# A change to a kernel

A Trainium2 kernel in raw Bass. Each change is traced through the code before it is run; then its result is given, and at the end why.

## The inputs

From the reference program:

~~~python
D_MODEL = 1024
BATCH = 1
SEQ = 1024
DEPTH = 1
CHUNK = 64
QUERY_BLOCK = 128
FOX_HEAD_DIM = 64
N_FOX_HEADS = (D_MODEL // 2) // FOX_HEAD_DIM
D_FOX = N_FOX_HEADS * FOX_HEAD_DIM
GDN_HEAD_DIM = 128
N_GDN_HEADS = (D_MODEL // 2) // GDN_HEAD_DIM
D_GDN = N_GDN_HEADS * GDN_HEAD_DIM
D_MIX = D_FOX + D_GDN
CONV_K = 4
D_FF = 4 * D_MODEL
EPS = 1e-6
PROJ_SIZES = (D_FOX, D_FOX, D_FOX, N_FOX_HEADS, D_GDN, D_GDN, D_GDN, N_GDN_HEADS, N_GDN_HEADS, D_GDN)
D_PROJ = sum(PROJ_SIZES)
kernel_name = "fox_gdn_hymba_sandwich_block"
_drawn_inputs = setup_inputs
def setup_inputs(seed: int = 0) -> dict:
    key = jax.random.key(seed)
    ks = jax.random.split(key, 16)
    f32 = jnp.float32
    def gain(k, n):
        return 1.0 + 0.1 * jax.random.normal(k, (n,), f32)
    x = jax.random.normal(ks[0], (BATCH, SEQ, D_MODEL), f32)
    pre_mix_norm = gain(ks[1], D_MODEL)
    w_in = jax.random.normal(ks[2], (D_MODEL, D_PROJ), f32) * D_MODEL ** -0.5
    fox_f_bias = 3.0 + 0.5 * jax.random.normal(ks[3], (N_FOX_HEADS,), f32)
    fox_out_norm = gain(ks[4], FOX_HEAD_DIM)
    gdn_conv_w = jax.random.normal(ks[5], (CONV_K, 3 * D_GDN), f32) * CONV_K ** -0.5
    gdn_a_log = jnp.log(jax.random.uniform(ks[6], (N_GDN_HEADS,), f32, 1.0, 16.0))
    dt = jnp.exp(jax.random.uniform(ks[7], (N_GDN_HEADS,), f32, np.log(1e-3), np.log(1e-1)))
    gdn_dt_bias = dt + jnp.log(-jnp.expm1(-dt))
    gdn_out_norm = gain(ks[8], GDN_HEAD_DIM)
    w_out = jax.random.normal(ks[9], (D_MIX, D_MODEL), f32) * D_MIX ** -0.5
    post_mix_norm = gain(ks[10], D_MODEL)
    pre_mlp_norm = gain(ks[11], D_MODEL)
    w_up = jax.random.normal(ks[12], (D_MODEL, D_FF), f32) * D_MODEL ** -0.5
    w_down = jax.random.normal(ks[13], (D_FF, D_MODEL), f32) * D_FF ** -0.5
    post_mlp_norm = gain(ks[14], D_MODEL)
    return {"x": x, "pre_mix_norm": pre_mix_norm, "w_in": w_in, "fox_f_bias": fox_f_bias,
            "fox_out_norm": fox_out_norm, "gdn_conv_w": gdn_conv_w, "gdn_a_log": gdn_a_log,
            "gdn_dt_bias": gdn_dt_bias, "gdn_out_norm": gdn_out_norm, "w_out": w_out,
            "post_mix_norm": post_mix_norm, "pre_mlp_norm": pre_mlp_norm, "w_up": w_up,
            "w_down": w_down, "post_mlp_norm": post_mlp_norm}
def setup_inputs(seed=0):
    import zlib
    import numpy as np
    out = dict(_drawn_inputs(seed))
    spreads = {}
    factors = {}
    for name, (base, spread) in spreads.items():
        noise = np.random.default_rng([zlib.crc32(name.encode()), seed]).standard_normal(out[name].shape)
        drawn = base * np.exp(spread * noise) if base else spread * noise
        out[name] = __import__('jax').numpy.asarray(drawn.astype(out[name].dtype))
    for name, factor in factors.items():
        out[name] = (out[name] * factor).astype(out[name].dtype)
    return out
~~~

## The kernel

This version passes the check below. Parts that the changes do not touch are left out, as marked.

~~~python
# ... lines 1 to 4 stand in the diff
F32R = mybir.dt.float32r
BF16 = mybir.dt.bfloat16
ALU = mybir.AluOpType
ACT = mybir.ActivationFunctionType
AX_X = mybir.AxisListType.X
P = 128
SEQ = 1024
D = 1024
# ... lines 13 to 19 left out
FOX_HEADS, FOX_DIM = 8, 64
GDN_HEADS, GDN_DIM = 4, 128
D_GDN = GDN_HEADS * GDN_DIM
D_FOX = FOX_HEADS * FOX_DIM
TAPS = 4
# ... lines 25 to 27 left out
FQ, FK, FV, FF = 0, D_FOX, 2 * D_FOX, 3 * D_FOX
GQ = FF + FOX_HEADS
GK, GV = GQ + D_GDN, GQ + 2 * D_GDN
GB = GQ + 3 * D_GDN
GA = GB + GDN_HEADS
GZ = GA + GDN_HEADS
# ... lines 34 to 39 left out
PAIR_KINDS = [("FV", 0), ("GZ", 0), ("GQ", 0), ("FQ", 0), ("GK", 0), ("FK", 0), ("GV", 0),
              ("FV", 2), ("GQ", 2), ("GZ", 2), ("GK", 2), ("FQ", 2), ("GV", 2), ("FK", 2)]
NPAIR = len(PAIR_KINDS)
CONV_KIND = {"GQ": 0, "GK": 1, "GV": 2}
def pair_is_conv(f):
    return PAIR_KINDS[f][0] in CONV_KIND
CONV_PAIRS = [f for f in range(NPAIR) if pair_is_conv(f)]
PAIR_OF = {(kind, h + side): f for f, (kind, h) in enumerate(PAIR_KINDS) for side in range(2)}
ROW_CUM, ROW_BETA, ROW_G, ROW_REST = 0, 32, 64, 96
BETA, MINUS_G, G_EXP, G_REST = range(4)
HT = NT // 2
IDENT, DECAY_MASK, LEVEL_MASK = 0, 1, 2
# ... lines 52 to 68 left out
ACT_READS = ("fv", "z", "knT", "qnT", "qdT", "kbT", "X", "W")
# ... lines 70 to 77 left out
PHASE, LAST_PHASE, FOX_START = 90.0, 34.0, 8.0
PLAN = {"pe": [], "act": [], "dve": [], "pool": [], "sp": []}
def at(engine, time, *item):
    PLAN[engine].append((time, item))
def plan_prep(p):
    steps = ([("fv", g, 0) for g in range(2)] if p == 0 else []) + HEAD_PREP
    names = [(p,) + s for s in steps] + [(p + 1, "fv", g, 0) for g in range(2) if p + 1 < GDN_HEADS]
    for n, name in enumerate(names):
        t = p * PHASE + (n + 0.5) * PHASE / len(names)
        h, what, g, lev = name
        at("pe", t, "fill", name)
        if what in ("k", "q"):
            at("act", t + 0.7, "square", name)
            at("dve", t + 1.4, "mean", name)
            at("pool", t + 1.9, "power", name)
            at("dve", t + 3.2, "scale", name)
# ... lines 94 to 104 stand in the diff
            at("pool", t + 1.5, "level", (h, g, 0))
# ... lines 106 to 110 left out
        if what in ("v", "z", "k", "q", "fv") and g == 1 and h + 1 < GDN_HEADS:
# ... lines 112 to 140 left out
def plan_fox():
    total, share = sum(fox_weight(i) for i in range(NFT)), 0.87
    starts, done = [], 0.0
    for i in range(NFT + 2):
        part = done / total
# ... lines 146 to 153 stand in the diff
        n, qb = divmod(i, NT)
        at("pool", b - 3.0, "queries", i)
        at("pe", b, "scores", i)
        at("dve", b + 0.6 + 0.07 * nk, "max", i)
        at("act", b + 1.6 + 0.2 * nk, "exp", i)
# ... lines 159 to 188 left out
ORDER = {engine: [item for _, item in sorted(items, key=lambda x: x[0])] for engine, items in PLAN.items()}
def numbered_of(engine, *kinds):
    return numbered([item for item in ORDER[engine] if item[0] in kinds])
FILLS = [item[1] for item in ORDER["pe"] if item[0] == "fill"]
FILL = numbered(FILLS)
# ... lines 194 to 203 left out
def norms_of(t):
    return max(count for (_, (_, tile)), count in NORM.items() if tile == t)
IN_PRE = 2
IN_BEFORE = [(0, 1), (1, 1), (0, 2), (1, 2)]
def in_turns(f):
    return (6, 7, 5, 4, 3) if f < IN_PRE else (1, 6, 7, 5, 2, 4, 3)
# ... lines 210 to 216 stand in the diff
        return ("A", "X", "B", "A")[IN_BEFORE.index((f, i))]
    return {1: "A", 2: "B"}.get(i, i)
IN_RING_BEFORE, _user = {}, {}
for _n in IN_SPLIT_ORDER:
    IN_RING_BEFORE[_n] = _user.get(in_ring_of(*_n))
    _user[in_ring_of(*_n)] = _n
def in_splits_after(f, i):
    if f + 1 == NPAIR:
        return ()
    count, target = IN_SPLIT[(0, 3)], 0
    for g in range(f + 1):
        for j in in_turns(g):
            count = max(count, target)
# ... lines 230 to 236 left out
CONV_SHARE = ((0, 2), (2, 4), (4, 6), (6, 8), (8, 10), (10, 11), (11, 12))
def conv_count(f, done):
    return len(CONV_OPS) * CONV_PAIRS.index(f) + done
def stores_of(f):
    return 32 * (f // 2 + 1)
# ... lines 242 to 245 left out
def build(nc, x, pre_mix_norm, w_in, fox_f_bias, fox_out_norm, gdn_conv_w, gdn_a_log,
# ... lines 247 to 253 left out
    with ExitStack() as ctx:
# ... lines 255 to 257 left out
        def banks(first, count=1):
            return ps[:, first * 512:(first + count) * 512]
        def placed(name, at, shape, dt=F32):
            return nc.alloc_sbuf_tensor_at(name, shape, dt, offset=at)
# ... lines 262 to 264 left out
        ident = const[:, IDENT, :]
        gates_all = placed("gates_all", 143616, [P, 4, GDN_HEADS, NT])
        conv_all = placed("conv_all", 144128, [P, TAPS * 3 * GDN_HEADS])
# ... lines 268 to 280 left out
        conv_rows = placed("conv_rows", 146880, [TAPS * 3 * GDN_HEADS, P])
# ... lines 282 to 288 left out
        gate_y = placed("gate_y", 131328, [P, SEQ])
        gate_u = placed("gate_u", 110848, [P, SEQ])
        gate_rows = gate_u
# ... lines 292 to 316 left out
        kk_raw = placed("kk_raw", 24704, [P, SEQ])
# ... lines 318 to 320 left out
        kd = [placed(f"kd{s}", at, [P, NT, P]) for s, at in enumerate(SET_AT)]
        qdT = [placed(f"qdT{s}", at + 4096, [P, NT, P]) for s, at in enumerate(SET_AT)]
        a_t = [placed(f"a_t{s}", at + 8192, [P, NT, P]) for s, at in enumerate(SET_AT)]
        w_all = [placed(f"w_all{s}", at + 12288, [P, NT, P]) for s, at in enumerate(SET_AT)]
# ... lines 325 to 330 stand in the diff
        probs_t = [placed(f"probs_t{s}", 135296 + 2048 * s, [P, 4, P]) for s in range(2)]
        q_hi = [placed(f"q_hi{s}", 139392 + 512 * s, [P, P], F32R) for s in range(2)]
        q_lo = [placed(f"q_lo{s}", 140416 + 512 * s, [P, P], F32R) for s in range(2)]
        state = placed("state", 141440, [P, P])
        v_new = placed("v_new", 141952, [P, P])
# ... lines 336 to 349 left out
# ... lines 350 to 356 stand in the diff
# ... lines 357 to 369 left out
        turned_ps = banks(4)
        fills = [banks(1), banks(2), banks(3)]
        scan_ps, fox_s, fox_t, fox_o = banks(0), banks(4, 2), banks(6), banks(7)
# ... lines 373 to 382 left out
        def conv_tap(f, s, tap):
# ... lines 384 to 389 stand in the diff
# ... lines 390 to 395 left out
        params_loaded = sem("params_loaded")
# ... lines 397 to 416 left out
        gate_act = sem("gate_act")
        gate_dve = sem("gate_dve")
        gate_turned = sem("gate_turned")
        conv_ready = sem("conv_ready")
        gates_copied = sem("gates_copied")
        gates_exp = sem("gates_exp")
        stored = sem("stored")
# ... lines 424 to 426 left out
        i_s_ready = sem("i_s_ready")
        i_hi_ready = sem("i_hi_ready")
        i_lo_ready = sem("i_lo_ready")
        i_done = sem("i_done")
        i_p1_copied = sem("i_p1_copied")
        i_c11_copied = sem("i_c11_copied")
        i_step = sem("i_step")
# ... lines 434 to 436 left out
        proj_stored = [sem(f"proj_stored{s}") for s in range(2)]
# ... lines 438 to 444 left out
        filled = sem("filled")
# ... lines 446 to 448 left out
        scan_v = sem("scan_v")
# ... lines 450 to 453 left out
        k_hi_ready = sem("k_hi_ready")
        k_lo_ready = sem("k_lo_ready")
# ... lines 456 to 463 left out
        fox_pv = sem("fox_pv")
# ... lines 465 to 468 left out
        tail_mean = sem("tail_mean")
# ... lines 470 to 474 left out
        def after(eng, f, i):
            eng.wait_ge(i_done, IN_UP[(f, i)])
# ... lines 477 to 479 left out
        PARAM_LOADS = 9
# ... lines 481 to 484 left out
        for _f in range(NPAIR):
# ... lines 486 to 499 left out
        def i_s_count(f, i):
            return 4 * f + I_S_ORDER.index(i) + 1
# ... lines 502 to 585 left out
        o_square = sem("o_square")
# ... lines 587 to 634 left out
        UP, SPLIT = numbered(UP_ORDER), numbered(SPLIT_ORDER)
# ... lines 636 to 722 left out
        def _(sp):
# ... lines 724 to 731 left out
            def load_i_top(f):
                sp.dma_start(i_top[f % 2][:, :, :], i_columns(f, 0)).then_inc(top_loaded[f % 2], 16)
            def load_i_bot(f):
                sp.dma_start(i_bot[f % 2][:, :, :], i_columns(f, 1)).then_inc(bot_loaded[f % 2], 16)
# ... lines 736 to 765 left out
            def store_pair(f):
                kind, h = PAIR_KINDS[f]
                for s in range(2):
                    if kind == "FV" or kind == "FK":
                        sp.wait_ge(i_step, in_c(f, "c12"))
                        sp.wait_ge(i_c11_copied, f + 1)
                        src = side(f, s)[:, HALO:HALO + SEQ]
                    else:
# ... lines 774 to 794 stand in the diff
                wait_projected(sp, "G" + kind.upper(), h)
                dst = c_raw[kind] if h else c_first[kind]
                sp.dma_start(dst[:, :], proj_dram[h, KIND_ROW["G" + kind.upper()], :, :]).then_inc(c_loaded[kind], 16)
            def load_v_fox(h):
                if h >= 1:
                    sp.wait_ge(filled, FILL[(h - 1, "fv", 1, 0)])
                wait_projected(sp, "FV", h)
                sp.dma_start((v_fox if h else v_fox_first)[:, :], proj_dram[h, KIND_ROW["FV"], :, :]).then_inc(v_fox_loaded, 16)
# ... lines 803 to 833 left out
            def load_w_out(c):
# ... lines 835 to 837 left out
# ... lines 838 to 862 stand in the diff
# ... lines 863 to 865 left out
                elif what == "fv":
# ... lines 867 to 986 left out
        def _(act):
# ... lines 988 to 1025 left out
            def p1_out(f):
                after(act, f, 1)
                if f >= 3:
                    act.wait_ge(i_step, in_c(f - 3, "u2"))
                elif f == 2:
                    act.wait_ge(gate_dve, 4)
                    act.wait_ge(gate_act, 5)
                nc.scalar.activation(i_p1[f % 3][:, :], i_bank(f, "a"), ACT.Copy).then_inc(i_p1_copied, 1)
# ... lines 1034 to 1041 left out
            def c11_out(f):
                after(act, f, 2)
                side_free(f)
                nc.scalar.activation(o_top[f % 2][:, tokens(0)], i_bank(f, "a"), ACT.Copy).then_inc(i_c11_copied, 1)
# ... lines 1046 to 1114 left out
            def gates(n):
# ... lines 1116 to 1118 left out
                elif n == 1:
                    act.wait_ge(gate_act, 1)
                    nc.scalar.activation(gate_u[:, :], gate_u[:, :], ACT.Exp, scale=-1.0).then_inc(gate_act, 1)
                elif n == 2:
                    nc.scalar.activation(row_a[:, 1:2], row_a[:, 0:1], ACT.Exp).then_inc(gate_act, 1)
                    act.wait_ge(gate_act, 2)
                    nc.scalar.activation(gate_u[:, :], gate_u[:, :], ACT.Ln, bias=1.0).then_inc(gate_act, 1)
            def gates_out(half):
                act.wait_ge(gate_turned, 2 + half)
# ... lines 1128 to 1168 stand in the diff
                    act.wait_ge(state_ready, (p - 1) * (NCHUNK + 1))
                last = decay[:, :, :].rearrange("p t d -> p (t d)")[:, CHUNK - 1::CHUNK]
                nc.scalar.activation(g_last[p % 2][:, :], last, ACT.Exp).then_inc(act_prep, 1)
            def decay_out(p):
                act.wait_ge(pool_prep, POOL_PREP[("decay", p)])
                for t in range(NT):
                    done = nc.scalar.activation(decay[:, t, :], decay[:, t, :], ACT.Exp, bias=gates_all[:, MINUS_G, p, t:t + 1])
                done.then_inc(act_prep, 1)
# ... lines 1177 to 1182 stand in the diff
                nc.scalar.activation((kn if what == "k" else qn)[:, :, :], bank4(FILL[name] - 1), ACT.Square).then_inc(act_prep, 1)
            def read(name):
                p, what, g, _ = name
                s, four = p % 2, slice(4 * g, 4 * g + 4)
# ... lines 1187 to 1192 stand in the diff
                    act.wait_ge(fox_pv, last_chunk(16 * (p - 1) - 1) + 1)
                nc.scalar.activation(dst, bank4(FILL[name] - 1), ACT.Copy).then_inc(act_prep, 1)
            def p_chunk(i, c):
                n = FOX_CHUNK[(i, c)]
                nb = min(4, FOX_TILES[i][2] + 1 - 4 * c)
                act.wait_ge(fox_turned, n + 1)
                if n >= 2:
                    act.wait_ge(fox_pv, n - 1)
                nc.scalar.activation(probs_t[0][:, 0:nb, :], fox_t[:, 0:nb * P].rearrange("p (t d) -> p t d", t=nb), ACT.Copy).then_inc(pt_act, 1)
            def fox_exps(i):
# ... lines 1203 to 1205 left out
                if n >= 2 and qb % HT == 0:
                    act.wait_ge(tail_mean, MEAN[("fox", n - 2, qb // HT)])
                nc.scalar.activation(probs[i % 2][:, 0:nk], probs[i % 2][:, 0:nk], ACT.Exp, bias=row_min[:, i % 2:i % 2 + 1], scale=-1.0,
                                     accum_out=row_sum[:, n % 2, qb:qb + 1]).then_inc(fox_exp, 1)
# ... lines 1210 to 1215 stand in the diff
                nc.scalar.activation(sq_fox[:, :], fox_o[:, 0:FOX_DIM], ACT.Square, accum_out=fox_ss[:, hh, qb:qb + 1]).then_inc(fox_read, 1)
            def o_out(h, c):
                n = h * NCHUNK + c
                act.wait_ge(state_ready, h * (NCHUNK + 1) + c + 2)
                nc.scalar.activation(mixed_gdn(c // HT, h)[:, c % HT, :], scan_ps[:, 2 * P:3 * P], ACT.Copy).then_inc(o_read, 1)
            def gdn_square(h, c):
# ... lines 1222 to 1229 left out
            def w_hi_part(c):
                act.wait_ge(group_loaded[NT + c], 16)
                if c == 0:
# ... lines 1233 to 1262 stand in the diff
                if t >= 2:
                    act.wait_ge(out_done, t - 1)
                nc.scalar.activation(m_hi[t % 2][:, :, :], mixed_banks(t).rearrange("p (k m) -> p k m", k=KT), ACT.Copy).then_inc(m_hi_ready, 1)
# ... lines 1266 to 1460 left out
        def _(dve):
# ... lines 1462 to 1474 left out
            def i_lo(f, i):
                r = in_ring_of(f, i)
                dve.wait_ge(i_hi_ready, IN_SPLIT[(f, i)])
                nc.vector.tensor_tensor(i_ring_lo[r][:, :, :], i_weights(f, i), i_ring_hi[r][:, :, :].bitcast(F32), ALU.subtract).then_inc(i_lo_ready, 1)
# ... lines 1479 to 1550 left out
            def gates_out(half):
                dve.wait_ge(gate_turned, 2 + half)
                cols = slice(half * HT, (half + 1) * HT)
                nc.vector.tensor_copy(gates_all[:, BETA, :, cols], turned_gates(ROW_BETA)).then_inc(gates_copied, 1)
                nc.vector.tensor_scalar(gates_all[:, MINUS_G, :, cols], turned_gates(ROW_G), -1.0, None, ALU.mult).then_inc(gates_copied, 1)
            def c_out(f, i):
# ... lines 1557 to 1579 left out
            def conv(f, a, b):
                for op in range(a, b):
# ... lines 1582 to 1585 left out
                    if tap > 1:
# ... lines 1587 to 1613 stand in the diff
                dve.wait_ge(act_prep, ACT_PREP[("square", name)])
                nc.vector.tensor_reduce(sums[:, which, :], tile[:, :, :], AX_X, ALU.add).then_inc(norm_sum, 1)
                dve.wait_ge(norm_sum, NORM_SUM[("mean", name)])
                nc.vector.tensor_scalar(means[:, which, :], sums[:, which, :], EPS, None, ALU.add).then_inc(dve_prep, 1)
            def norm_scale(name):
                p, what, g, _ = name
                which, tile = (0, kn) if what == "k" else (1, qn)
                dve.wait_ge(pool_prep, POOL_PREP[("power", name)])
                nc.vector.scalar_tensor_tensor(out=tile[:, :, :], in0=bank4(FILL[name] - 1), scalar=1.0 if what == "k" else GDN_DIM ** -0.5,
                                               in1=wide(powers[:, which, :], P), op0=ALU.mult, op1=ALU.mult).then_inc(dve_prep, 1)
            def k_beta(name):
                p, _, g, _ = name
# ... lines 1626 to 1631 stand in the diff
                s, four = p % 2, slice(4 * g, 4 * g + 4)
# ... lines 1633 to 1638 stand in the diff
                    dst = n_low[:, g, :, :] if what == "N" else a_t[s][:, four, :]
                    nc.vector.tensor_tensor(dst, src, decay[:, four, :], ALU.mult).then_inc(dve_prep, 1)
                elif what == "M0":
                    nc.vector.tensor_tensor(t_inv[:, g, :, :], stacked(ident, 4), src, ALU.subtract).then_inc(dve_prep, 1)
                elif what == "TX":
                    nc.vector.tensor_tensor(t_inv[:, g, :, :], t_inv[:, g, :, :], src, ALU.subtract).then_inc(dve_prep, 1)
# ... lines 1645 to 1650 left out
            def p_chunk(i, c):
                n = FOX_CHUNK[(i, c)]
                nb = min(4, FOX_TILES[i][2] + 1 - 4 * c)
                dve.wait_ge(fox_turned, n + 1)
                if n >= 2:
                    dve.wait_ge(fox_pv, n - 1)
                nc.vector.tensor_copy(probs_t[1][:, 0:nb, :], fox_t[:, 0:nb * P].rearrange("p (t d) -> p t d", t=nb)).then_inc(pt_dve, 1)
            def fox_scores(i):
# ... lines 1659 to 1667 left out
            def scan_v_new(h, c):
                dve.wait_ge(scan_v, h * NCHUNK + c + 1)
                nc.vector.tensor_tensor(v_new[:, :], u_all[h % 2][:, c, :], scan_ps[:, 0:P], ALU.subtract).then_inc(v_new_ready, 1)
            def scan_state(h, c):
                dve.wait_ge(scan_done, h * NCHUNK + c + 1)
                dve.wait_ge(state_ready, h * (NCHUNK + 1) + c + 1)
                nc.vector.scalar_tensor_tensor(out=state[:, :], in0=state[:, :], scalar=g_last[h % 2][:, c:c + 1],
                                               in1=scan_ps[:, P:2 * P], op0=ALU.mult, op1=ALU.add).then_inc(state_ready, 1)
            def state_zero(h):
                if h >= 1:
                    dve.wait_ge(state_ready, h * (NCHUNK + 1))
                nc.vector.memset(state[:, :], 0.0).then_inc(state_ready, 1)
            def mean(tail):
# ... lines 1681 to 1691 left out
            def fox_norm(n, qb):
# ... lines 1693 to 1698 left out
            def gdn_norm(h, c):
                dve.wait_ge(tail_power, TAIL[("gdn", h, c // HT)])
                dve.wait_ge(z_normed, h + 1)
# ... lines 1702 to 1735 stand in the diff
                nc.vector.tensor_tensor(m_lo[t % 2][:, :, :], mixed_banks(t).rearrange("p (k m) -> p k m", k=KT), m_hi[t % 2][:, :, :].bitcast(F32),
                                        ALU.subtract).then_inc(m_lo_ready, 1)
            def h2_lo_part(t):
                dve.wait_ge(h2_raw_ready, t + 1)
                cols = slice(t * P, (t + 1) * P)
                nc.vector.tensor_tensor(ba_lo[:, :, cols], banks(6, 2).rearrange("p (k m) -> p k m", k=KT), ba_hi[:, :, cols].bitcast(F32),
                                        ALU.subtract).then_inc(h2_lo_ready, 1)
# ... lines 1743 to 2149 left out
        def _(pe):
# ... lines 2151 to 2203 left out
            def turn_gates(half):
# ... lines 2205 to 2224 left out
            in_up(1, 2)
            pe.wait_ge(gate_w_lo_ready, 1)
            pe.wait_ge(x_lo, NT - 1)
            left = [(0, i_ba_hi[:, 0:HK, :], i_ba_lo[:, 0:HK, :]), (HK, i_ba_hi[:, HK:KT, :], i_ba_lo[:, HK:KT, :])]
# ... lines 2229 to 2244 stand in the diff
                last.then_inc(filled, 1)
            def four_turned(f, src):
                for i in range(4):
                    last = nc.tensor.transpose(bank(f)[:, i * P:(i + 1) * P], src(i), ident)
                last.then_inc(filled, 1)
            def prep(name):
# ... lines 2251 to 2258 left out
                f = FILL[name] - 1
# ... lines 2260 to 2267 stand in the diff
                        pe.wait_ge(v_fox_loaded, 16 * (p + 1))
# ... lines 2269 to 2319 left out
            def scores(i):
                n, qb = i // NT, i % NT
                pe.wait_ge(q_ready, i + 1)
                if qb == 0:
# ... lines 2324 to 2336 stand in the diff
                pe.wait_ge(pt_act if n % 2 == 0 else pt_dve, n // 2 + 1)
            def turn(i, c):
# ... lines 2339 to 2346 left out
            def times_v(i, c):
# ... lines 2348 to 2358 left out
            def scan_first(h, c):
# ... lines 2360 to 2363 left out
                if c == 0:
                    pe.wait_ge(act_prep, ACT_PREP[("read", (h, "W", 1, 0))])
                    pe.wait_ge(dve_prep, DVE_PREP[("read", (h, "U", 1, 0))])
                nc.tensor.matmul(scan_ps[:, 0:P], w_all[s][:, c, :], state[:, :], start=True, stop=True).then_inc(scan_v, 1)
            def scan_second(h, c):
                s = h % 2
                pe.wait_ge(v_new_ready, h * NCHUNK + c + 1)
# ... lines 2371 to 2390 stand in the diff
# ... lines 2391 to 2545 left out
    args.append(nc.dram_tensor("gate_dram", (FOX_HEADS + GDN_HEADS, SEQ), F32, kind="Internal").ap())
# ... lines 2547 to 2550 left out
~~~

## The check

Each version is built for the chip and then run in the instruction-level simulator with its race detector on. The run must end, and the outputs must be finite and agree with the reference within bounds. A version can fail by a data race, a semaphore race, a deadlock, NaN or inf, wrong values, a read of memory that it has not written, or a refusal by the build. The simulator fills memory that was never written with NaN and refuses most reads of bytes that still belong to an earlier tile.

## Change 1, to the kernel above

~~~diff
--- before.py
+++ after.py
@@ -1,4 +1,5 @@
 from contextlib import ExitStack
+import itertools
 import concourse.bass as bass
 from concourse import mybir
 F32 = mybir.dt.float32
@@ -94,11 +95,11 @@
             if what == "k":
                 at("dve", t + 3.9, "kb", name)
         else:
-            at("act" if what in ACT_READS else "dve", t + 0.7, "read", name)
+            at("act" if what in ACT_READS else "dve", t + (2.6 if (h, what, g) == (0, "v", 0) else 0.7), "read", name)
         if what == "k" and g == 0:
-            at("act", t + 0.1, "gl", h)
-            at("pool", t + 0.2, "decay", h)
-            at("act", t + 5.0, "decay", h)
+            at("act", t + (3.7 if h == 0 else 0.1), "gl", h)
+            at("pool", t + (4.9 if h == 0 else 0.2), "decay", h)
+            at("act", t + (5.8 if h == 0 else 5.0), "decay", h)
         if what in ("knT", "kbT", "qnT"):
             at("pool", t + 0.8, {"knT": "kd", "kbT": "kbg", "qnT": "qd"}[what], name)
         elif what == "N":
@@ -146,8 +147,8 @@
         starts.append(FOX_START + part / share * (GDN_HEADS * PHASE - FOX_START) if part < share
                       else GDN_HEADS * PHASE + (part - share) / (1 - share) * LAST_PHASE)
         done += fox_weight(i) if i < NFT else 2.5
-    at("act", FOX_START - 4.0, "k_hi", 0)
-    at("dve", FOX_START - 2.6, "k_lo", 0)
+    at("act", 0.0, "k_hi", 0)
+    at("dve", 0.0, "k_lo", 0)
     for i in range(NFT):
         b, nxt, end = starts[i], starts[i + 1], starts[i + 2]
         nk = FOX_TILES[i][2] + 1
@@ -210,7 +211,7 @@
 IN_SPLIT_ORDER, IN_UP_ORDER = list(IN_BEFORE), list(IN_BEFORE)
 for _f in range(NPAIR):
     IN_SPLIT_ORDER += [(_f, i) for i in in_turns(_f)]
-    IN_UP_ORDER += [(_f, i) for i in ((1, 6, 2, 7, 5, 4, 3) if _f == NPAIR - 1 else in_turns(_f))]
+    IN_UP_ORDER += [(_f, i) for i in ((1, 6, 5, 7, 2, 4, 3) if _f == NPAIR - 1 else in_turns(_f))]
 IN_UP, IN_SPLIT = numbered(IN_UP_ORDER), numbered(IN_SPLIT_ORDER)
 def in_ring_of(f, i):
     if (f, i) in IN_BEFORE:
@@ -325,6 +326,7 @@
         u_all = [placed(f"u_all{s}", at + 16384, [P, NT, P]) for s, at in enumerate(SET_AT)]
         z_tok = [placed(f"z_tok{s}", at + 20480, [P, NT, P]) for s, at in enumerate(SET_AT)]
         mixed_half = [placed(f"mixed_half{s}", at, [P, HT, D]) for s, at in enumerate((94336, 147392))]
+        k_first = placed("k_first", 159680, [P, SEQ], F32R)
         k_split = [placed(f"k_split{s}", 110720 + 4096 * s, [P, SEQ], F32R) for s in range(2)]
         cum_row = [placed(f"cum_row{s}", at, [P, SEQ]) for s, at in enumerate((123008, 118912))]
         probs = [placed(f"probs{s}", 127104 + 4096 * s, [P, SEQ]) for s in range(2)]
@@ -350,7 +352,7 @@
         wait_holder = placed("wait_holder", 146272, [P, 1])
         c_raw = {"z": placed("c_raw_z", 163776, [P, SEQ]), "v": placed("c_raw_v", 167872, [P, SEQ]),
                  "k": placed("c_raw_k", 180160, [P, SEQ]), "q": placed("c_raw_q", 184256, [P, SEQ])}
-        c_first = {"z": c_raw["z"], "v": c_raw["v"], "k": placed("c_first_k", 20608, [P, SEQ]), "q": placed("c_first_q", 73856, [P, SEQ])}
+        c_first = {"z": c_raw["z"], "v": placed("c_first_v", 147392, [P, SEQ]), "k": placed("c_first_k", 20608, [P, SEQ]), "q": c_raw["q"]}
         v_fox_first = placed("v_fox_first", 28800, [P, SEQ])
         v_fox = placed("v_fox", 171968, [P, SEQ])
         decay = placed("decay", 176064, [P, NT, P])
@@ -384,6 +386,8 @@
             kind, h = PAIR_KINDS[f]
             col = (tap * 3 + CONV_KIND[kind]) * GDN_HEADS + h + s
             return conv_all[:, col:col + 1]
+        def k_parts(n):
+            return k_split[n % 2] if n else k_first
         def mixed_fox(half, h):
             return mixed_half[half][:, :, h * P:(h + 1) * P]
         def mixed_gdn(half, h):
@@ -774,21 +778,6 @@
                         sp.wait_ge(post_done, POST[(f, s)])
                         src = conv_y[s][:, :] if pair_is_conv(f) else side(f, s)[:, HALO:HALO + SEQ]
                     sp.dma_start(proj_dram[h + s, KIND_ROW[kind], :, :], src).then_inc(proj_stored[f % 2], 16)
-            for f in range(NPAIR):
-                if f + 2 < NPAIR:
-                    sp.wait_ge(i_s_ready, i_s_count(f, 3))
-                    sp.wait_ge(i_lo_ready, IN_SPLIT[(f, 4)])
-                    load_i_top(f + 2)
-                    load_i_bot(f + 2)
-                if f >= 2 and pair_is_conv(f - 2):
-                    store_pair(f - 2)
-                if f >= 1 and not pair_is_conv(f - 1):
-                    store_pair(f - 1)
-                if f == 2:
-                    sp.wait_ge(gate_dve, 5)
-                    sp.dma_start(gate_dram[0:FOX_HEADS, :], gate_rows[ROW_CUM:ROW_CUM + FOX_HEADS, :]).then_inc(stored, 16)
-                    sp.dma_start(gate_dram[FOX_HEADS:FOX_HEADS + GDN_HEADS, :], gate_rows[ROW_G:ROW_G + GDN_HEADS, :]).then_inc(stored, 16)
-            sp.wait_ge(stored, 32)
             def load_c(kind, h):
                 if h >= 1:
                     sp.wait_ge(filled, FILL[(h - 1, kind, 1, 0)])
@@ -838,25 +827,43 @@
                 if c >= 7:
                     sp.wait_ge(w_out_lo, c - 6)
                 sp.dma_start(w_out_raw[c % 7][:, :, :], w_out_k[:, :, c * P:(c + 1) * P]).then_inc(group_loaded[NT + c], 16)
+            for f in range(NPAIR):
+                if f + 2 < NPAIR:
+                    sp.wait_ge(i_s_ready, i_s_count(f, 3))
+                    sp.wait_ge(i_lo_ready, IN_SPLIT[(f, 4)])
+                    load_i_top(f + 2)
+                    load_i_bot(f + 2)
+                if f == NPAIR - 1:
+                    sp.wait_ge(i_s_ready, i_s_count(f - 1, 3))
+                    sp.wait_ge(i_lo_ready, IN_SPLIT[(f - 1, 4)])
+                    load_c("k", 0)
+                    load_v_fox(0)
+                if f >= 2 and pair_is_conv(f - 2):
+                    store_pair(f - 2)
+                if f >= 1 and not pair_is_conv(f - 1):
+                    store_pair(f - 1)
+                if f == 2:
+                    sp.wait_ge(gate_dve, 5)
+                    sp.dma_start(gate_dram[0:FOX_HEADS, :], gate_rows[ROW_CUM:ROW_CUM + FOX_HEADS, :]).then_inc(stored, 16)
+                    sp.dma_start(gate_dram[FOX_HEADS:FOX_HEADS + GDN_HEADS, :], gate_rows[ROW_G:ROW_G + GDN_HEADS, :]).then_inc(stored, 16)
+            sp.wait_ge(stored, 32)
             sp.wait_ge(i_lo_ready, len(IN_SPLIT_ORDER))
             sp.wait_ge(i_s_ready, 4 * NPAIR)
-            load_c("k", 0)
             load_kk(0)
-            load_v_fox(0)
             after(sp, NPAIR - 1, 1)
             load_q2(0)
             after(sp, NPAIR - 1, 6)
+            load_c("v", 0)
             load_cum(0)
-            after(sp, NPAIR - 1, 2)
+            after(sp, NPAIR - 1, 5)
             load_c("q", 0)
             after(sp, NPAIR - 1, 7)
             load_g_row(0)
             store_pair(NPAIR - 2)
-            load_c("v", 0)
+            load_c("z", 0)
             store_pair(NPAIR - 1)
-            load_c("z", 0)
+            after(sp, NPAIR - 1, 2)
             load_fox(1)
-            after(sp, NPAIR - 1, 5)
             for item in ORDER["sp"]:
                 what, n = item[1:]
                 if what == "fox":
@@ -1128,41 +1135,16 @@
                 act.wait_ge(gates_copied, 2 * half + 2)
                 for kind, row in ((G_EXP, ROW_G), (G_REST, ROW_REST)):
                     nc.scalar.activation(gates_all[:, kind, :, half * HT:(half + 1) * HT], turned_gates(row), ACT.Exp).then_inc(gates_exp, 1)
-            for f in range(NPAIR):
-                for n, i in enumerate(in_turns(f)):
-                    if i == 1:
-                        p1_out(f)
-                    elif i == 2:
-                        c11_out(f)
-                    for g, j in in_splits_after(f, i):
-                        i_hi(g, j)
-                    if f == 0:
-                        gates(n)
-                    if f == 1 and n == 2:
-                        act.wait_ge(gate_dve, 4)
-                        nc.scalar.activation(gate_rows[ROW_BETA:ROW_BETA + GDN_HEADS, :], gate_y[ROW_BETA:ROW_BETA + GDN_HEADS, :], ACT.Exp,
-                                             scale=-1.0).then_inc(gate_act, 1)
-                    if f == 2 and n in (1, 4):
-                        gates_out(n // 4)
-                    if f >= 1 and pair_is_conv(f - 1):
-                        if n < 2:
-                            tap0(f - 1, n)
-                        elif n == 4:
-                            post(f - 1, 0)
-                    elif f >= 1 and PAIR_KINDS[f - 1][0] in ("GZ", "FQ") and n < 2:
-                        post(f - 1, n)
-                    if f >= 2 and n == 0 and pair_is_conv(f - 2):
-                        post(f - 2, 1)
-                    if f == NPAIR - 1 and n == 6:
-                        post(f - 1, 1)
             def k_hi(n):
                 act.wait_ge(kk_loaded, 32 * (n + 1))
-                if n >= 2:
+                if n >= 3:
                     act.wait_ge(fox_scored, NT * (n - 1))
-                elif n == 0:
+                elif n == 1:
                     for s in range(2):
                         act.wait_ge(proj_stored[s], stores_of(NPAIR - 2 + s))
-                nc.scalar.activation(k_split[n % 2][:, :], kk_raw[:, :], ACT.Copy).then_inc(k_hi_ready, 1)
+                elif n == 0:
+                    after(act, NPAIR - 1, 6)
+                nc.scalar.activation(k_parts(n)[:, :], kk_raw[:, :], ACT.Copy).then_inc(k_hi_ready, 1)
             def g_last_out(p):
                 act.wait_ge(g_row_loaded, 16 * (p + 1))
                 if p >= 2:
@@ -1177,6 +1159,8 @@
             def square(name):
                 p, what, g, _ = name
                 act.wait_ge(filled, FILL[name])
+                if p == 0 and g == 0:
+                    after(act, NPAIR - 1, 5)
                 if g == 1 or p >= 1:
                     before = (p, {"k": "knT", "q": "qnT"}[what], 0, 0) if g == 1 else (p - 1, {"k": "knT", "q": "qnT"}[what], 1, 0)
                     act.wait_ge(pool_prep, POOL_PREP[("kd" if what == "k" else "qd", before)])
@@ -1187,6 +1171,8 @@
                 dst = {"fv": v_tok[s][:, four, :], "z": z_tok[s][:, four, :], "knT": knT[:, :, :], "qnT": qnT[:, :, :], "kbT": kbT[:, :, :],
                        "qdT": qdT[s][:, four, :], "X": xb[:, g, :, :], "W": w_all[s][:, four, :]}[what]
                 act.wait_ge(filled, FILL[name])
+                if what == "fv" and g == 0 and p == 0:
+                    act.wait_ge(i_lo_ready, len(IN_SPLIT_ORDER))
                 if what == "z" and g == 0 and p >= 2:
                     act.wait_ge(mixed_ready, NORM[("gdn", (p - 2, NT - 1))])
                 if what == "fv" and g == 0 and p >= 2:
@@ -1210,6 +1196,8 @@
             def fox_out(i):
                 h, hh, qb = FOX_TILES[i]
                 act.wait_ge(fox_pv, last_chunk(i) + 1)
+                if i == HT:
+                    act.wait_ge(filled, FILL[(0, "v", 1, 0)])
                 nc.scalar.activation(mixed_fox(qb // HT, h)[:, qb % HT, hh * FOX_DIM:(hh + 1) * FOX_DIM], fox_o[:, 0:FOX_DIM], ACT.Copy)
                 if i >= 1:
                     act.wait_ge(fox_read, i)
@@ -1233,30 +1221,62 @@
                     act.wait_ge(filled, len(FILLS))
                     act.wait_ge(dve_prep, DVE_PREP[("read", (GDN_HEADS - 1, "U", 1, 0))])
                 nc.scalar.activation(big_hi[:, :, c * P:(c + 1) * P], w_out_raw[c % 7][:, :, :], ACT.Copy).then_inc(w_out_hi, 1)
-            for item in ORDER["act"]:
-                kind, n = item[:2]
-                if kind == "square":
-                    square(n)
-                elif kind == "read":
-                    read(n)
-                elif kind == "gl":
-                    g_last_out(n)
-                elif kind == "decay":
-                    decay_out(n)
-                elif kind == "exp":
-                    fox_exps(n)
-                elif kind == "copy":
-                    p_chunk(n, item[2])
-                elif kind == "out":
-                    fox_out(n)
-                elif kind == "o":
-                    o_out(n, item[2])
-                elif kind == "o_square":
-                    gdn_square(n, item[2])
-                elif kind == "k_hi":
-                    k_hi(n)
-                else:
-                    w_hi_part(n)
+            heads = iter(ORDER["act"])
+            def take(count):
+                for item in itertools.islice(heads, count):
+                    kind, n = item[:2]
+                    if kind == "square":
+                        square(n)
+                    elif kind == "read":
+                        read(n)
+                    elif kind == "gl":
+                        g_last_out(n)
+                    elif kind == "decay":
+                        decay_out(n)
+                    elif kind == "exp":
+                        fox_exps(n)
+                    elif kind == "copy":
+                        p_chunk(n, item[2])
+                    elif kind == "out":
+                        fox_out(n)
+                    elif kind == "o":
+                        o_out(n, item[2])
+                    elif kind == "o_square":
+                        gdn_square(n, item[2])
+                    elif kind == "k_hi":
+                        k_hi(n)
+                    else:
+                        w_hi_part(n)
+            for f in range(NPAIR):
+                for n, i in enumerate(in_turns(f)):
+                    if i == 1:
+                        p1_out(f)
+                    elif i == 2:
+                        c11_out(f)
+                    for g, j in in_splits_after(f, i):
+                        i_hi(g, j)
+                    if f == 0:
+                        gates(n)
+                    if f == 1 and n == 2:
+                        act.wait_ge(gate_dve, 4)
+                        nc.scalar.activation(gate_rows[ROW_BETA:ROW_BETA + GDN_HEADS, :], gate_y[ROW_BETA:ROW_BETA + GDN_HEADS, :], ACT.Exp,
+                                             scale=-1.0).then_inc(gate_act, 1)
+                    if f == 2 and n in (1, 4):
+                        gates_out(n // 4)
+                    if f == NPAIR - 1:
+                        take({1: 1, 3: 3, 6: 1}.get(n, 0))
+                    if f >= 1 and pair_is_conv(f - 1):
+                        if n < 2:
+                            tap0(f - 1, n)
+                        elif n == 4:
+                            post(f - 1, 0)
+                    elif f >= 1 and PAIR_KINDS[f - 1][0] in ("GZ", "FQ") and n < 2:
+                        post(f - 1, n)
+                    if f >= 2 and n == 0 and pair_is_conv(f - 2):
+                        post(f - 2, 1)
+                    if f == NPAIR - 1 and n == 6:
+                        post(f - 1, 1)
+            take(None)
             heads_over(act)
             def m_hi_part(t):
                 act.wait_ge(m_turned, t + 1)
@@ -1587,27 +1607,10 @@
                         dve.wait_ge(conv_step, conv_count(f, op))
                     nc.vector.scalar_tensor_tensor(out=dst, in0=side(f, s)[:, n * HALF + tap:(n + 1) * HALF + tap], scalar=conv_tap(f, s, tap),
                                                    in1=dst, op0=ALU.mult, op1=ALU.add).then_inc(conv_step, 1)
-            for f in range(NPAIR):
-                for n, i in enumerate(in_turns(f)):
-                    if i > 2:
-                        c_out(f, i)
-                    for g, j in in_splits_after(f, i):
-                        i_lo(g, j)
-                    if f == 0 and n >= 3:
-                        gates(n - 3)
-                    if f == 1 and n < 3:
-                        gates(n + 2)
-                    if f == 1 and n == 0:
-                        dve.wait_ge(gate_turned, 1)
-                        nc.vector.tensor_copy(conv_all[:, :], turned_ps[:, 0:TAPS * 3 * GDN_HEADS]).then_inc(conv_ready, 1)
-                    if f == 2 and n in (1, 4):
-                        gates_out(n // 4)
-                    if f >= 1 and pair_is_conv(f - 1):
-                        conv(f - 1, *CONV_SHARE[n])
             def k_lo(n):
                 dve.wait_ge(k_hi_ready, n + 1)
                 lower = slice(FOX_DIM, 2 * FOX_DIM)
-                nc.vector.tensor_tensor(k_split[n % 2][lower, :], kk_raw[lower, :], k_split[n % 2][lower, :].bitcast(F32), ALU.subtract).then_inc(k_lo_ready, 1)
+                nc.vector.tensor_tensor(k_parts(n)[lower, :], kk_raw[lower, :], k_parts(n)[lower, :].bitcast(F32), ALU.subtract).then_inc(k_lo_ready, 1)
             def norm_mean(name):
                 p, what, g, _ = name
                 which, tile = (0, kn) if what == "k" else (1, qn)
@@ -1626,6 +1629,8 @@
                 dve.wait_ge(dve_prep, DVE_PREP[("scale", name)])
                 if p >= 1:
                     dve.wait_ge(filled, FILL[(p - 1, "W", g, 0)])
+                elif g == 0:
+                    after(dve, NPAIR - 1, 4)
                 nc.vector.tensor_tensor(kbg[:, g, :, :], kn[:, :, :], wide(gates_all[:, BETA, p, 4 * g:4 * g + 4], P), ALU.mult).then_inc(dve_prep, 1)
             def read(name):
                 p, what, g, lev = name
@@ -1633,6 +1638,8 @@
                 src = bank4(FILL[name] - 1)
                 dve.wait_ge(filled, FILL[name])
                 if what == "v":
+                    if p == 0 and g == 0:
+                        after(dve, NPAIR - 1, 4)
                     nc.vector.tensor_tensor(vb[:, g, :, :], src, wide(gates_all[:, BETA, p, four], P), ALU.mult).then_inc(dve_prep, 1)
                 elif what in ("N", "A"):
                     dve.wait_ge(act_prep, ACT_PREP[("decay", p)])
@@ -1702,34 +1709,58 @@
                 o = mixed_gdn(c // HT, h)[:, c % HT, :]
                 nc.vector.scalar_tensor_tensor(out=o, in0=o, scalar=gdn_ms[:, c:c + 1], in1=z_tok[h % 2][:, c, :],
                                                op0=ALU.mult, op1=ALU.mult).then_inc(mixed_ready, 1)
-            for item in ORDER["dve"]:
-                kind, n = item[:2]
-                if kind == "mean":
-                    norm_mean(n)
-                elif kind == "scale":
-                    norm_scale(n)
-                elif kind == "kb":
-                    k_beta(n)
-                elif kind == "read":
-                    read(n)
-                elif kind == "max":
-                    fox_scores(n)
-                elif kind == "copy":
-                    p_chunk(n, item[2])
-                elif kind == "k_lo":
-                    k_lo(n)
-                elif kind == "zero":
-                    state_zero(n)
-                elif kind == "v_new":
-                    scan_v_new(n, item[2])
-                elif kind == "state":
-                    scan_state(n, item[2])
-                elif kind == "tail_mean":
-                    mean(n)
-                elif n == "fox":
-                    fox_norm(*item[2])
-                else:
-                    gdn_norm(*item[2])
+            heads = iter(ORDER["dve"])
+            def take(count):
+                for item in itertools.islice(heads, count):
+                    kind, n = item[:2]
+                    if kind == "mean":
+                        norm_mean(n)
+                    elif kind == "scale":
+                        norm_scale(n)
+                    elif kind == "kb":
+                        k_beta(n)
+                    elif kind == "read":
+                        read(n)
+                    elif kind == "max":
+                        fox_scores(n)
+                    elif kind == "copy":
+                        p_chunk(n, item[2])
+                    elif kind == "k_lo":
+                        k_lo(n)
+                    elif kind == "zero":
+                        state_zero(n)
+                    elif kind == "v_new":
+                        scan_v_new(n, item[2])
+                    elif kind == "state":
+                        scan_state(n, item[2])
+                    elif kind == "tail_mean":
+                        mean(n)
+                    elif n == "fox":
+                        fox_norm(*item[2])
+                    else:
+                        gdn_norm(*item[2])
+            for f in range(NPAIR):
+                for n, i in enumerate(in_turns(f)):
+                    if i > 2:
+                        c_out(f, i)
+                    for g, j in in_splits_after(f, i):
+                        i_lo(g, j)
+                    if f == 0 and n >= 3:
+                        gates(n - 3)
+                    if f == 1 and n < 3:
+                        gates(n + 2)
+                    if f == 1 and n == 0:
+                        dve.wait_ge(gate_turned, 1)
+                        nc.vector.tensor_copy(conv_all[:, :], turned_ps[:, 0:TAPS * 3 * GDN_HEADS]).then_inc(conv_ready, 1)
+                    if f == 2 and n in (1, 4):
+                        gates_out(n // 4)
+                    if f == NPAIR - 1:
+                        take({2: 1, 4: 1, 5: 2}.get(n, 0))
+                    if f >= 1 and pair_is_conv(f - 1):
+                        conv(f - 1, *CONV_SHARE[n])
+                    if f == NPAIR - 1 and n == 4:
+                        take(1)
+            take(None)
             heads_over(dve)
             def m_lo_part(t):
                 dve.wait_ge(m_hi_ready, t + 1)
@@ -2229,16 +2260,6 @@
             gate_products(0, left)
             pe.wait_ge(x_bt_lo, I_BT[(3, 1)])
             gate_products(1, [left[0], (0, i_bt_hi[5][:, :, :], i_bt_lo[5][:, :, :]), (HK, i_bt_hi[3][:, :, :], i_bt_lo[3][:, :, :])])
-            for f, i in IN_UP_ORDER[len(IN_BEFORE):]:
-                if (f, i) == (1, 6):
-                    pe.wait_ge(params_loaded, 16 * PARAM_LOADS)
-                    pe.wait_ge(i_c11_copied, 2)
-                    nc.tensor.transpose(turned_ps[:, 0:TAPS * 3 * GDN_HEADS], conv_rows[:, :], ident[0:TAPS * 3 * GDN_HEADS, 0:TAPS * 3 * GDN_HEADS]).then_inc(gate_turned, 1)
-                if (f, i) == (2, 1):
-                    turn_gates(0)
-                if (f, i) == (2, 2):
-                    turn_gates(1)
-                in_up(f, i)
             def four_products(f, lhs, rhs):
                 for i in range(4):
                     last = nc.tensor.matmul(bank(f)[:, i * P:(i + 1) * P], lhs(i), rhs(i), start=True, stop=True)
@@ -2260,8 +2281,8 @@
                 if f >= NFILL_BANKS:
                     wait_read(pe, FILLS[f - NFILL_BANKS])
                 else:
-                    pe.wait_ge(i_c11_copied, NPAIR)
-                    pe.wait_ge(i_step, 5 * NPAIR)
+                    pe.wait_ge(i_c11_copied, NPAIR - 1)
+                    pe.wait_ge(i_step, 5 * (NPAIR - 1))
                 tok = [slice((4 * g + i) * P, (4 * g + i + 1) * P) for i in range(4)]
                 if what == "fv":
                     if g == 0:
@@ -2324,13 +2345,15 @@
                     pe.wait_ge(k_lo_ready, n + 1)
                 if i == 0:
                     pe.wait_ge(masks_ready, 2)
+                    pe.wait_ge(i_c11_copied, NPAIR)
+                    pe.wait_ge(i_step, 5 * NPAIR)
                 else:
                     pe.wait_ge(fox_max, i)
                 nk = (qb + 1) * P
                 for ks in range(0, nk, 512):
                     ke = min(ks + 512, nk)
-                    nc.tensor.matmul(fox_s[:, ks:ke], q_hi[i % 2][:, :], k_split[n % 2][:, ks:ke], start=True, stop=False)
-                    nc.tensor.matmul(fox_s[:, ks:ke], q_lo[i % 2][:, :], k_split[n % 2][:, ks:ke], start=False, stop=True)
+                    nc.tensor.matmul(fox_s[:, ks:ke], q_hi[i % 2][:, :], k_parts(n)[:, ks:ke], start=True, stop=False)
+                    nc.tensor.matmul(fox_s[:, ks:ke], q_lo[i % 2][:, :], k_parts(n)[:, ks:ke], start=False, stop=True)
                 nc.tensor.matmul(fox_s[:, qb * P:nk], ident_bf[:, :], causal_bf[:, :], start=False, stop=True,
                                  skip_group_check=True).then_inc(fox_scored, 1)
             def wait_copied(n):
@@ -2371,20 +2394,35 @@
                 nc.tensor.matmul(scan_ps[:, 2 * P:3 * P], qdT[s][:, c, :], state[:, :], start=True, stop=False)
                 nc.tensor.matmul(scan_ps[:, 2 * P:3 * P], a_t[s][:, c, :], v_new[:, :], start=False, stop=True)
                 nc.tensor.matmul(scan_ps[:, P:2 * P], kd[s][:, c, :], v_new[:, :], start=True, stop=True).then_inc(scan_done, 1)
-            for item in ORDER["pe"]:
-                kind, n = item[:2]
-                if kind == "fill":
-                    prep(n)
-                elif kind == "scores":
-                    scores(n)
-                elif kind == "turn":
-                    turn(n, item[2])
-                elif kind == "pv":
-                    times_v(n, item[2])
-                elif kind == "scan_v":
-                    scan_first(n, item[2])
-                else:
-                    scan_second(n, item[2])
+            heads = iter(ORDER["pe"])
+            def take(count):
+                for item in itertools.islice(heads, count):
+                    kind, n = item[:2]
+                    if kind == "fill":
+                        prep(n)
+                    elif kind == "scores":
+                        scores(n)
+                    elif kind == "turn":
+                        turn(n, item[2])
+                    elif kind == "pv":
+                        times_v(n, item[2])
+                    elif kind == "scan_v":
+                        scan_first(n, item[2])
+                    else:
+                        scan_second(n, item[2])
+            for f, i in IN_UP_ORDER[len(IN_BEFORE):]:
+                if (f, i) == (1, 6):
+                    pe.wait_ge(params_loaded, 16 * PARAM_LOADS)
+                    pe.wait_ge(i_c11_copied, 2)
+                    nc.tensor.transpose(turned_ps[:, 0:TAPS * 3 * GDN_HEADS], conv_rows[:, :], ident[0:TAPS * 3 * GDN_HEADS, 0:TAPS * 3 * GDN_HEADS]).then_inc(gate_turned, 1)
+                if (f, i) == (2, 1):
+                    turn_gates(0)
+                if (f, i) == (2, 2):
+                    turn_gates(1)
+                in_up(f, i)
+                if f == NPAIR - 1:
+                    take({7: 3, 2: 1, 4: 1}.get(i, 0))
+            take(None)
             pe.wait_ge(w_out_lo, KT)
             def turn_mixed(t):
                 pe.wait_ge(mixed_ready, norms_of(t))
~~~

### Trace

1. Hunks, in order.
- `itertools` import.
- Plan times: the first "v" read moves to +2.6. For head 0, "gl" moves to +3.7, pool "decay" to +4.9 and act "decay" to +5.8.
- `k_hi`/`k_lo` 0 move to time 0.0.
- The last pair's up order becomes 1,6,5,7,2,4,3.
- New `k_first` at 159680. `c_first["v"]` moves to 147392 and `c_first["q"]` to 184256. `k_parts` picks the k tile.
- SP: the pair loop sits after its helpers, "k" and `v_fox` are loaded at f=13, and the tail loads are reordered.
- ACT, DVE and PE: the head lists become `take(count)`, with a few items taken inside pair 13.
- New `after(...)` waits in `square`, `k_beta` and the v read, plus waits in the fv read, `fox_out`, `k_hi`, `prep` and `scores`.

2. `k_first` spans 159680..163776 and ends where `c_raw_z` starts. `mixed_half[1]` spans 147392..163776, so `k_first` is its fourth token tile, used by qb=7. Can `fox_out(7)` write while scores still read? It waits for `fox_pv` of tile 7, which follows `scores(7)` on PE, the last tile with n=0. Matmuls complete in program order per the Trainium skill's TensorE page. From i=8, `k_parts(1)` is `k_split[1]`. Head 0's `o_out(0,7)` follows `scan_done`, which PE issues only after the W fill late in phase 0. The printed plan does not give its exact distance from `scores(7)`, but phase 0 is 90 long and fox starts at 8.

3. `c_first_v` spans 147392..151488, the first tile of `mixed_half[1]`. Its first fox writer is i=HT=4. The added `act.wait_ge(filled, FILL[(0, "v", 1, 0)])` orders that write after both v fills have read it. `o_out(0,4)` depends on the W fill, later still. This overlap is covered.

4. `k_split` rotation. n=1 uses slot 1 and waits for both final `proj_stored` counts. n=2 uses slot 0 for the first time, and the wait at n=1 on the same ACT queue covers it. n=3 reuses slot 1 and waits for `fox_scored` 8·2=16, exactly the end of n=1. n=2 needs no scored wait, since n=0 used `k_first`. `k_lo` and both matmuls use the same `k_parts(n)`, and the F32R dtype is unchanged.

5. Early SP loads at f=13. 20608 and 28800 seem to lie in the input staging area, whose placement lines are left out. The added waits are `i_s_count(12,3)` and `IN_SPLIT[(12,4)]`, the usual release of parity-0 staging. `kk_raw` at 24704 is still loaded after all splits. GK head 0 is pair 4 and FV head 0 is pair 0. Their stores are issued at f=6 and f=1, so `wait_projected` can be met. No store is issued at f=13 in the old loop either: pair 11 is FQ (stored at f=12) and pair 12 is conv. The stored state at these loads is therefore as before.

6. PSUM. Fills use banks 1, 2 and 3. `prep` now waits only for `i_c11_copied` 13 and `i_step` 65. Does pair 13 still accumulate there? `i_bank` is left out. The transpose into `turned_ps` (bank 4) before (1,6) waits for `i_c11_copied` 2, which matches pair 1's bank "a" being bank 4 and odd pairs living in 4..7. Pair 13 is odd, and pair 12's banks 0..3 are drained at counts 13 and 65. Fox banks 4..7 are first written by `scores(0)`, which gained the waits for 14 and 70. `turn` and `pv` follow it. Bank 0 waits behind the whole pair loop.

7. Deadlock on PE. After (13,7) three items are taken, after (13,2) one and after (13,4) one. If the fifth were `scores(0)` at time 8.0, it would wait for `i_step` 70, which needs (13,3) issued behind it: a certain hang. Fills stand at (n+0.5)·90/N, so the fifth is at 4.5·90/N, which is below 8 when N exceeds 50. `HEAD_PREP` is left out. The kinds (k,q,v,z; knT,kbT,qnT,qdT; N,A; M0; X, TX and XR per level; W,U; two groups each) give about 60 with six levels, plus four fv: N≈64 and a fifth fill near 6.3. That also fits the odd plan shifts. The suspicion is not closed by a printed line.

8. Run with step 1.41. PE takes fv0 (0.7), fv1 (2.1), k0 (3.5), v0 (4.9), q0 (6.3), if k, v, q is the order that the SP loads suggest. DVE order: `k_lo` 0, mean 4.9, scale 6.7, kb 7.4, v read 7.5, then q0's mean 7.7, before max(0) 8.7. Its takes sum to 1+1+1+2=5, so it stops exactly before q0's mean. ACT: `k_hi`, fv0 1.4, fv1 2.8, square 4.2, q0's square 7.0, gl 7.2. Takes of 1+3+1 end at q0's square, before gl and exp. The counts match the list.

9. Cross waits in that run. ACT n=1 `k_hi(0)` needs `kk_loaded`. SP issues it after splits that are all emitted by f=12, since `in_splits_after` is empty at f=13. ACT n=3 needs fills 0..2, which PE issues after (13,7) with no wait on a later ACT item. PE's fourth fill waits for fv0's read and the fifth for fv1's, both in ACT's n=3 take. DVE's mean needs that square, and scale needs Pool's power. Pool reaches it after queries(0) at 5.0, whose loads follow (13,1). Pool's code is left out. ACT's gl needs `g_row`, loaded before SP's `store_pair(12)` waits for `post(12,1)`, which is issued before gl. No cycle is seen.

10. Up order against c_out order. DVE visits 6,7,5 while PE issues 6,5,7. `after(dve,13,7)` uses `IN_UP`, so it waits for the later count and (13,5) is then already complete. The splits are made in the order 7,5, so PE's waiting for 5 first only implies 7. This cannot strand PE unless 7 needs 5's bank, and that line is left out.

11. Writes that once hid behind the fills' wait for 70. `kn` by square: (13,5) waited. `kbg` and `vb`: (13,4). `v_tok` fv: all `i_lo_ready`, with sums implied by `kk_loaded`. `qn` at q0: the (13,5) wait again. All later fills follow (13,3) on PE, so `filled` covers their readers. SP: 147392 after 6, 184256 after 5, z at 163776 after 7 and `store_pair(12)`. Ring and side addresses are left out, but each moved access carries its own release, and `load_fox(1)` waits for 2 with 5 already behind it.

12. SP swaps z before `store_pair(13)`. z thus loses that store's wait for `i_step` "c12" of pair 13. An overlap of 163776 with ring 4, 3 or 2 would be a race if no other wait ordered the z load behind their matmuls. No printed address shows one. Scopes: `heads` is local to each engine function and `islice(heads, None)` drains the rest, so no item is lost or repeated.

13. Weighing. No printed line yields a fault. The hang of step 7 needs N≤50, and the take counts matching on three engines speaks against it. A race would need a hidden overlap, with z at 163776 or `k_first` at 159680 the first places. The riskiest new access is the ACT write of `k_first` during pair 13, closed by `after(act, NPAIR - 1, 6)`. The forecast is a pass, with a data race as the leading alternative.

Verdict before the run: it passes the check (chance of passing: 77 in 100).

### Result

The version failed with a data race.

~~~text
RaceCondition: Single-core race (core 0)
WRITE(mixed_half0_154) without proper synchronization with prior op READ(o_top1_125) that updates proj_stored1 to 208, but this WRITE only waited on proj_stored1 >= 192. The prior op is SDMA packets on HWDGE queue of SP (qSPDynamicHW) engines 0,1,2,3,4,5,6,7,8,9,10,11,12,13,14,15 (#90 on engine 0).
Prior Instruction I-496 :  SP DMACopy wait:S[i_c11_copied]>=14 out=[dt.float32@proj_dram_set+2621440:[[1024, 128], [1, 1024]]] in=[dt.float32@o_top1_125_set+3:[[1027, 128], [1, 1024]]] queue=qSPDynamicHW mode=Copy oob_is_err=True cce_op=AluOpType.bypass single_packet=False ant_dge_precooked=True  update:S[proj_stored1]+=16
Current Instruction I-1884 : ACT Activation wait:S[fox_pv]>=2 out=[dt.float32@mixed_half0_154_set+1024:[[4096, 128], [1, 64]]] in=[dt.float32@ps_set+3584:[[4096, 128], [1, 64]], 0, 1, 0] func=ActivationFunctionType.Copy 
~~~

## Trying a fix

The `ACT` write lies 1024 elements into `mixed_half0`: the `qb` 1, head 0 copy of `fox_out(1)`. `I-496` is the first side's store of pair 13, reading `o_top1`; it raises `proj_stored1` from 192 to 208, and `stores_of(13)` is 224. Before the change `k_hi(0)` waited for both final store counts ahead of every `fox_out` on ACT. The change moved that wait to `n == 1`, so tile 1 has only 192 behind it. `fox_pv` says nothing of SP's stores. The repair can put the final counts before the first write to `mixed_half0`. `fox_out(0)` suits: all later ACT writes there follow it, `k_hi(0)` stays early, and both counts return, since the second side's source likely overlaps too.

~~~diff
--- before.py
+++ after.py
@@ -1197,4 +1197,7 @@
                 h, hh, qb = FOX_TILES[i]
                 act.wait_ge(fox_pv, last_chunk(i) + 1)
+                if i == 0:
+                    for s in range(2):
+                        act.wait_ge(proj_stored[s], stores_of(NPAIR - 2 + s))
                 if i == HT:
                     act.wait_ge(filled, FILL[(0, "v", 1, 0)])
~~~

Both counts reach 224 and no further store raises them, so the wait covers the reads of both sides. `fox_out(0)` comes after ACT's pair loop, which holds `post(12, 1)` and the last `c11_out`; SP's stores need nothing issued behind it, so no cycle is expected. No space changes. The remaining risk is a second race hidden by the first, in a head tile or late load whose address is left out. Chance of passing: 76 in 100.

The patched version passed the check.

The pass confirms that the wait for both counts ahead of `fox_out(0)` cures the race; the patched version was not run on a chip. It gives up any overlap of the first `fox_out` writes with the last stores. "since the second side's source likely overlaps too" guesses at left-out placements, and the full 224 on `proj_stored[1]` does not rest on it. Both sides of pair 13 raise that semaphore and `store_pair` has no wait between them for the first store to end, so 208 could be reached before the first side's read has finished. `proj_stored[0]` counts the even pairs' stores, pair 12's last. Whether that wait is needed rests on left-out placements, and no run tested it alone.

## Why change 1 failed

The rule that decides the case is the Trainium skill's, from its DMA page: only the full completion count shows that a DMA has finished. Before the change, `k_hi(0)` stood ahead of every `fox_out` on ACT's in-order queue, so its two store waits stood ahead of both its own `k_split` write and the `fox_out` writes to `mixed_half[0]`.

A chip can be harmed: an early write would put Fox output into the stored K rows.

The trace in hindsight. Step 4 took up the moved wait, "n=1 uses slot 1 and waits for both final `proj_stored` counts", and asked only whether the `k_split` slots stayed safe. It did not ask what followed the old wait on ACT between `k_hi(0)` and `k_hi(1)`. Steps 2 and 3 studied `mixed_half[1]` and never `mixed_half[0]` at 94336.

Step 11 then said "each moved access carries its own release". The `fox_out` hunk shows otherwise: it adds a release only for `i == HT`, while tiles 0 to 2 write `mixed_half[0]` with no store wait. The address of `o_top1` is not printed, but the old wait on the last stores and its move from `n == 0` to `n == 1` are. Step 13 rightly held that a race would need a hidden overlap, but it passed over this printed sign of where to look and named z and `k_first` as the first places. Its forecast of a pass was false.

The possible hang of step 7 and the z overlap of step 12 concern lines that the patched version keeps. It passed, so neither fault arises in the simulator. Step 2 left the gap before head 0's `o_out(0,7)` open, and the patched version keeps that too.

To carry over. When a wait moves later on an in-order engine queue, list every instruction between the old and new place, and the work on other engines that was ordered through it, and check whether any touches memory that the wait also released. Where a DMA reads such memory, an engine that waits on its semaphore knows that it has finished only at the full count.
